# A change to a kernel

A Trainium2 kernel in Tile. Each change is traced through the code before it is run; then its result is given, and at the end why.

## The inputs

From the reference program:

~~~python
D_MODEL = 1024
BATCH = 1
SEQ = 512
DEPTH = 2
GRID_W = 64
CTX_LEN = 256
N_MIXERS = 3
EPS = 1e-6
N_HEADS = 16
N_KV_HEADS = 4
HEAD_DIM = D_MODEL // N_HEADS
Q_PER_KV = N_HEADS // N_KV_HEADS
QKV_DIM = (N_HEADS + 2 * N_KV_HEADS) * HEAD_DIM
ROPE_THETA = 10000.0
Q_BLOCK = 128
POOL_WINDOWS = (2, 4, 8, 16)
POOL_GROUP = D_MODEL // len(POOL_WINDOWS)
SSM_D_INNER = 2 * D_MODEL
SSM_HEAD_DIM = 64
SSM_HEADS = SSM_D_INNER // SSM_HEAD_DIM
SSM_GROUPS = 4
SSM_HPG = SSM_HEADS // SSM_GROUPS
SSM_STATE = 128
SSM_CONV = 4
SSM_CHUNK = 128
SSM_GN = SSM_GROUPS * SSM_STATE
SSM_CONV_DIM = SSM_D_INNER + 2 * SSM_GN
SSM_IN_DIM = SSM_D_INNER + SSM_CONV_DIM + 2 * SSM_HEADS
DT_MIN = 0.001
DT_MAX = 0.1
MOE_GROUPS = 4
MOE_EXPERTS_PER_GROUP = 8
MOE_EXPERTS = MOE_GROUPS * MOE_EXPERTS_PER_GROUP
MOE_TOPK = 2
MOE_HIDDEN = 512
MOE_BLOCK = 256
N_ATTN_LAYERS = (DEPTH + 2) // N_MIXERS
N_POOL_LAYERS = (DEPTH + 1) // N_MIXERS
N_SSM_LAYERS = DEPTH // N_MIXERS
~~~

The reference program's inputs, by name, type and shape:

~~~text
x: float32 [1, 512, 1024]
c: float32 [1, 1024]
ctx: float32 [1, 256, 1024]
c_ctx: float32 [1024]
w_ada: float32 [2, 1024, 6144]
b_ada: float32 [2, 6144]
norm_mix_g: float32 [2, 1024]
norm_ffn_g: float32 [2, 1024]
final_norm_g: float32 [1024]
attn_w_qkv: float32 [1, 1024, 1536]
attn_w_o: float32 [1, 1024, 1024]
attn_q_norm_g: float32 [1, 64]
attn_k_norm_g: float32 [1, 64]
pool_w: float32 [1, 4, 256, 256]
pool_scale: float32 [1, 1024]
ssm_w_in: float32 [0, 1024, 5184]
ssm_conv_w: float32 [0, 4, 3072]
ssm_conv_b: float32 [0, 3072]
ssm_dt_bias: float32 [0, 2, 32]
ssm_a_log: float32 [0, 2, 32]
ssm_d: float32 [0, 2, 32]
ssm_norm_g: float32 [0, 2048]
ssm_w_out: float32 [0, 2048, 1024]
moe_w_router_group: float32 [2, 1024, 4]
moe_w_router_expert: float32 [2, 1024, 32]
moe_w_gate_up: float32 [2, 32, 1024, 1024]
moe_w_down: float32 [2, 32, 512, 1024]
~~~

## The kernel

This version passes the check below. Parts that the changes do not touch are left out, as marked.

~~~python
from collections import deque
from contextlib import ExitStack
import numpy as np
import concourse.bass as bass
import concourse.tile as tile
from concourse import bacc, mybir
from concourse.bass import ds
from concourse.bass_utils import run_bass_kernel_spmd
F32 = mybir.dt.float32
F32R = mybir.dt.float32r
BF16 = mybir.dt.bfloat16
I32 = mybir.dt.int32
# ... lines 13 to 15 left out
PSUM = bass.MemoryType.PSUM
D = 1024
KD = D // 128
SEQ = 512
# ... lines 20 to 23 left out
HD = 64
# ... lines 25 to 28 left out
NE = 32
# ... lines 30 to 36 left out
EPS = 1e-6
BIG = 1e30
S8_SLOTS = 22
RING = 12
ADA_FIRST = 8
ADA_STEPS = (4, 4, 2, 2)
# ... lines 43 to 49 stand in the diff
for _n, _w in (("ident", 128), ("iota", SEQ), ("tcol", NT), ("w8", EPG), ("w4", NG),
               ("edge", 4 * 16), ("tri", 128), ("cos", NT * HD), ("sin", NT * HD)):
    _C[_n] = (_off, _off + _w)
    _off += _w
NCONST = _off
def make_consts():
    c = np.zeros((128, NCONST), np.float32)
# ... lines 57 to 80 left out
class Stream:
# ... lines 82 to 86 left out
    def add(self, src, shape, key=None):
        self.todo.append((src, shape, key))
    def fill(self, limit=None):
        if limit is not None:
            self.limit = limit
        while self.todo and self.out < self.limit:
            src, shape, key = self.todo.popleft()
            t = self.pool.tile(shape, F32, tag="s8", name="wt")
            for z, part in enumerate(src if isinstance(src, list) else [src]):
                self.nc.sync.dma_start(t[:, z] if isinstance(src, list) else t, part)
            self.ready.append((key, t))
            self.out += 1
    def get(self, *key):
        while True:
# ... lines 101 to 104 left out
            self.fill(max(self.limit, self.out + 1))
    def done(self, n=1):
        self.out -= n
        self.fill()
def bcast_rows(ap, n):
    return bass.AP(tensor=ap.tensor, offset=ap.offset, ap=[[0, 128], [1, n]])
# ... lines 111 to 116 left out
class Banks:
    def __init__(self, pool, bufs, names=None):
        self.pool, self.bufs, self.names = pool, bufs, names or {}
    def tile(self, shape, dt, tag=None, name=None, bufs=None):
        tag = self.names.get(tag, tag)
        return self.pool.tile(shape, dt, tag=tag, name=name, bufs=self.bufs[tag])
class Fixed:
    def __init__(self, banks):
        self.tiles = {t: [banks.tile([128, 512], F32, tag=t, name="f" + t) for _ in range(n)] for t, n in banks.bufs.items()}
        self.n = dict.fromkeys(self.tiles, 0)
    def tile(self, shape, dt, tag=None, name=None, bufs=None):
        self.n[tag] += 1
        return self.tiles[tag][self.n[tag] % len(self.tiles[tag])]
class Kernel:
    def __init__(self, tc, a, out, stop=None):
        self.tc, self.nc, self.a, self.out, self.stop = tc, tc.nc, a, out, stop
    def build(self):
        tc, nc, a = self.tc, self.nc, self.a
        with ExitStack() as es:
            self.es = es
            pool = lambda s, name, bufs=1, **k: s.enter_context(tc.tile_pool(name=name, bufs=bufs, **k))
            self.pool = pool
            self.cp = pool(es, "const")
            self.dp = pool(es, "dram", space=bass.MemoryType.DRAM)
            self.sm = pool(es, "small", 2)
            self.s8 = pool(es, "s8", S8_SLOTS)
            es.enter_context(tc.manual_schedule())
            self.load_consts()
            self.plan_stream()
            with ExitStack() as sa:
                self.attention_layer(sa)
            with ExitStack() as sm:
                self.mp = pool(sm, "moe", 1)
# ... lines 150 to 159 stand in the diff
                if self.stop == "pool":
                    return self.dump_x()
                self.route()
                self.final(self.moe(1, self.prepare_final(), self.gained))
    def dump_x(self):
        for j in range(NT):
            self.nc.sync.dma_start(self.out[j * 128:(j + 1) * 128], self.x(j))
    def load_x(self):
        self.xt = [self.big([128, 2, D], F32, "x") for _ in range(2)]
        for j in range(NT):
            self.nc.sync.dma_start(self.x(j), self.a["x"][j * 128:(j + 1) * 128])
    def x(self, j):
        return self.xt[j // 2][:, j % 2]
    def load_consts(self):
# ... lines 174 to 180 left out
        self.xc = self.big([128, NC_, D], F32, "xc")
# ... lines 182 to 191 left out
        self.ones = cp.tile([128, 32], F32, name="ones")
        nc.vector.memset(self.ones, 1.0)
# ... lines 194 to 198 left out
    def gate_biases(self, i, queue):
        for h, m in enumerate((2, 5)):
            queue.dma_start(self.gates[64 * h:64 * h + 64].rearrange("(j c) n -> j c n", c=32)[:, 0],
                              self.a["b_ada"][i, m * D:(m + 1) * D].rearrange("(j n) -> j n", j=2))
# ... lines 203 to 205 left out
    def plan_stream(self):
# ... lines 207 to 232 left out
        def up(i, p):
            if p in ENDS:
                for k in range(KD):
                    st.add([rows2(a["moe_w_gate_up"][i, e], k // 2)[:, k % 2] for e in (2 * p, 2 * p + 1)], [128, 2, D])
                return
            for q in range(4):
                for e in (2 * p, 2 * p + 1):
                    st.add(rows2(a["moe_w_gate_up"][i, e], q), [128, 2, D])
        def down(i, p):
# ... lines 242 to 247 left out
            for q in range(2):
                for e in (2 * p, 2 * p + 1):
                    st.add(rows2(a["moe_w_down"][i, e], q), [128, 2, D])
# ... lines 251 to 270 left out
    def ada_part(self):
# ... lines 272 to 280 left out
        if self.ada_k == 4 * KD:
            self.ada_rows = self.sm.tile([128, 512], F32, name="ada_rows", bufs=1)
            nc.vector.tensor_copy(self.ada_rows, self.ada_ps)
    def ada_sums(self, i, b, other=()):
        nc = self.nc
        acc = self.big([128, 2048], F32, "acc")
        self.acc.append(acc)
        for k in range(KD):
            w = self.st.get("ada", i, b, k)
            for j in range(4):
                q = slice(j * 512, (j + 1) * 512)
                if k in other:
                    nc.scalar.activation(w[:, q] if k else acc[:, q], w[:, q], AF.Copy, scale=self.cond[:, k, 0:1])
                    if k:
                        nc.gpsimd.tensor_tensor(acc[:, q], acc[:, q], w[:, q], op=ALU.add)
                elif k == 0:
                    nc.vector.tensor_scalar(acc[:, q], w[:, q], self.cond[:, k, 0:1], None, op0=ALU.mult)
                else:
                    nc.vector.scalar_tensor_tensor(acc[:, q], w[:, q], self.cond[:, k, 0:1], acc[:, q], op0=ALU.mult, op1=ALU.add)
                if j == 3:
                    self.st.done()
                yield
    def ada_sums2(self, i, b):
        nc = self.nc
        acc = self.big([128, 2048], F32, "acc")
        self.acc.append(acc)
        for k in range(KD):
            w = self.st.get("ada", i, b, k)
            u, v = slice(0, ADA_CUT), slice(ADA_CUT, 2048)
            if k:
                nc.vector.scalar_tensor_tensor(acc[:, u], w[:, u], self.cond[:, k, 0:1], acc[:, u], op0=ALU.mult, op1=ALU.add)
                nc.scalar.activation(w[:, v], w[:, v], AF.Copy, scale=self.cond[:, k, 0:1])
                nc.gpsimd.tensor_tensor(acc[:, v], acc[:, v], w[:, v], op=ALU.add)
            else:
                nc.vector.tensor_scalar(acc[:, u], w[:, u], self.cond[:, k, 0:1], None, op0=ALU.mult)
                nc.scalar.activation(acc[:, v], w[:, v], AF.Copy, scale=self.cond[:, k, 0:1])
            self.st.done()
            yield
    def ada_total(self, i, b, no_dve=False):
        nc = self.nc
        p = self.bank("tr")
        acc = self.acc.popleft()
        for j in range(4):
            nc.tensor.matmul(p[32 * j:32 * j + 32], self.ones, acc[:, j * 512:(j + 1) * 512], start=True, stop=True,
                             tile_position=(0, 32 * j))
        rows = self.sm.tile([128, 512], F32, name="ada_rows", bufs=1)
        (nc.scalar.copy if no_dve else nc.vector.tensor_copy)(rows, p)
        return lambda: self.ada_place(i, b, rows, no_dve=no_dve)
    def ada_some(self, n):
        for _ in range(n):
            k = next(self.ada, None)
# ... lines 332 to 343 left out
    def ada_place(self, i, b, rows, tag="tr", no_dve=False):
# ... lines 345 to 349 left out
        p = self.bank(tag)
# ... lines 351 to 370 left out
    def row_bcast(self, bank, m, g, eng=None):
        nc = self.nc
        for h in range(2):
            j = (0 if m == 2 else 2) + h
            p = bank("tr")
            nc.tensor.matmul(p, self.ident[:, 32 * j:32 * j + 1].to_broadcast([128, 128]), self.gates, start=True, stop=True)
            (nc.scalar.copy if eng is nc.scalar else nc.vector.tensor_copy)(g[:, h * 512:(h + 1) * 512], p)
    def rstd_steps(self, r, ss, first, name):
        nc, sm, n = self.nc, self.sm, r.shape[1]
# ... lines 380 to 389 left out
    def rstd_of(self, ss, n, d, name, fill=None):
        nc, sm = self.nc, self.sm
        v = sm.tile([128, n], F32, name=name + "v")
        nc.vector.tensor_scalar(v, ss, 1.0 / d, EPS, op0=ALU.mult, op1=ALU.add)
        r = sm.tile([128, n], F32, name=name + "r")
        nc.scalar.activation(r, v, AF.Sqrt)
        if fill:
            fill()
        nc.vector.reciprocal(r, r)
        t = sm.tile([128, n], F32, name=name + "t")
        nc.vector.tensor_mul(t, r, r)
        nc.vector.tensor_mul(t, t, v)
        nc.vector.tensor_scalar(t, t, -0.5, 1.5, op0=ALU.mult, op1=ALU.add)
        nc.vector.tensor_mul(r, r, t)
        return r
    def sumsq(self, xs, outs):
        nc = self.nc
        ss = self.sm.tile([128, len(xs)], F32, name="ss")
# ... lines 408 to 415 left out
        return self.s8.tile(shape, dt, tag="s8", name=name)
    def split(self, w, hi, lo, eng=None):
        self.nc.scalar.activation(hi, w, AF.Copy)
        (eng or self.nc.vector).tensor_tensor(lo, w, hi.bitcast(F32), op=ALU.subtract)
    def weight_parts(self, *key, engs=(None,)):
        whl, steps = {}, []
        def step(h, k):
            if k == 0:
                w = self.st.get(*key, h)
                for part in range(2):
                    whl[part, h] = self.big([128, 4, 512], F32R, "whl")
                whl[h] = w
            self.split(whl[h][:, k], whl[0, h][:, k], whl[1, h][:, k], engs[k % len(engs)])
            if k == 3:
                self.st.done()
        return whl, deque(lambda h=h, k=k: step(h, k) for h in range(2) for k in range(4))
# ... lines 432 to 451 left out
    def project(self, s1):
        nc, a, st, pool, sm, ps, ps3 = self.nc, self.a, self.st, self.pool, self.sm, self.ps, self.ps3
# ... lines 454 to 490 left out
        js = (4, 5)
        ss = sm.tile([128, 2], F32, name="ss2")
# ... lines 493 to 509 left out
        def h_make(cond, k):
            tg = f"q{k % 3 + 1}"
            h32 = tp.tile([128, 512], F32, tag=tg, bufs=2, name="h32")
            if cond == 0:
                if k % 4 == 0:
                    for part in range(2):
                        hT[part, k // 4] = self.big([128, 4, SEQ], F32R, "hT")
                hi, lo = (hT[z, k // 4][:, k % 4] for z in range(2))
            else:
                hi, lo = (hT[z, 2][:, k:k + 2].rearrange("p k t -> p (k t)") for z in range(2))
# ... lines 520 to 523 left out
            nc.vector.tensor_copy(hi, h32)
            (nc.vector if k % 4 < 2 else nc.gpsimd).tensor_tensor(lo, h32, hi.bitcast(F32), op=ALU.subtract)
        for k in range(KD):
            h_turn(1, k)
        for _ in range(4 * KD):
            self.ada_part()
        whl, work = self.weight_parts("qkv", 2, engs=(nc.vector, nc.gpsimd))
        js = range(NT)
        ss = sm.tile([128, NT], F32, name="ss4")
        for _ in range(4):
            work.popleft()()
        self.ada_end()
        for part in range(2):
            hT[part, 2] = self.big([128, KD, CTX], F32R, "hTc")
        for z in range(4):
            h_make(1, 2 * z)
            for _ in range((0, 1, 1, 2)[z]):
                work.popleft()()
            if z >= 2:
                square(js, 2 * z - 4, nc.scalar, ss)
                square(js, 2 * z - 3, nc.vector, ss)
        r = self.rstd_of(ss, NT, D, "n4")
        for j, eng in enumerate((nc.scalar, nc.gpsimd, nc.vector, nc.gpsimd)):
            scale(js, j, eng, r)
        heads = lambda z: z.rearrange("p (h d) -> p h d", d=HD)
        def product(ch, j, whl, half=None):
            p = self.ps3.tile([128, 512], F32, tag="mm", name="pmm")
            if j < NT:
                self.matmul3(p, lambda z, k: hT[z, k // 4][:, k % 4, j * 128:(j + 1) * 128], whl, half=half)
            else:
                self.matmul3(p, lambda z, k: hT[z, 2][:, k, (j - NT) * 128:(j - NT + 1) * 128], whl, half=half)
            return p
        def turned(ch, j, p, meanwhile):
            nh, tab = (8, tabs["q"]) if ch < 2 else (NKV, tabs["k"])
            w = nh * HD
            sq = tp.tile([128, 512], F32, tag="q2", name="sq", bufs=2)
# ... lines 560 to 565 left out
            ss = sm.tile([128, nh], F32, name=f"ssh{nh}")
            nc.vector.tensor_reduce(ss, heads(sq[:, :w]), axis=AX, op=ALU.add)
            r = self.rstd_of(ss, nh, HD, f"h{nh}", meanwhile)
            q1 = tp.tile([128, 8, HD], F32, name="q1", bufs=2)[:, :nh]
# ... lines 570 to 573 left out
            q2 = tp.tile([128, 8, HD], F32, name="q2", bufs=2)[:, :nh]
# ... lines 575 to 577 left out
            q3 = tp.tile([128, 8, HD], F32, name="q3", bufs=2)[:, :nh]
            nc.vector.tensor_tensor(q3, q1, tab[:, 0, j][:, None, :].to_broadcast([128, nh, HD]), op=ALU.mult)
            return ch, j, q3, q2
        def parted(ch, j, q3, q2, eng=nc.vector):
# ... lines 582 to 585 left out
            hl = ap.tile([128, 8, 2, HD], F32R, name="hl")
            if eng is nc.gpsimd:
                eng.tensor_copy(hl[:, :, 0], q3)
                eng.tensor_tensor(hl[:, :, 1], q3, hl[:, :, 0].bitcast(F32), op=ALU.subtract)
            elif ch < 2:
                self.split(q3, hl[:, :, 0], hl[:, :, 1])
            else:
                self.split(q3[:, :, None, :].to_broadcast([128, NKV, 2, HD]), hl[:, :NKV], hl[:, NKV:])
            return ch, j, hl
        def place(ch, j, hl):
            tok = slice(j * 128, (j + 1) * 128)
            if self.kT is None:
                self.kT = [self.big([128, 2, NKEY], F32R, "kT") for _ in range(4)]
            if ch < 2 and j == 0:
                self.qT[ch] = [self.big([128, 4, SEQ], F32R, "qT") for _ in range(2)]
            for h4 in range(2):
                pt = self.ps3.tile([128, 512], F32R, tag="tr", name="pqt")
                for h in range(4):
                    nc.tensor.transpose(pt[:, h * 128:(h + 1) * 128], hl[:, 4 * h4 + h].rearrange("p a d -> p (a d)"), ident_r)
                if ch < 2:
                    later.append((self.qT[ch][h4][:, :, tok], pt.rearrange("p (h t) -> p h t", h=4)))
                else:
                    for kp in range(2):
                        later.append((self.kT[2 * kp + h4][:, :, tok],
                                      pt[:, kp * 256:(kp + 1) * 256].rearrange("p (h t) -> p h t", h=2)))
        later = []
        def placed():
            while later:
                nc.scalar.activation(*later.pop(0), AF.Copy)
# ... lines 615 to 628 left out
        def others(n, work):
            def meanwhile():
                if n - 2 in P2:
                    P3[n - 2] = parted(*P2.pop(n - 2))
                if work:
                    work.popleft()()
# ... lines 635 to 638 left out
            if work:
                work.popleft()()
            while P3:
                place(*P3.pop(min(P3)))
# ... lines 643 to 647 left out
        work = deque()
        for n, (ch, j) in enumerate(seq):
            if n in (0, 6, 10):
                while work:
                    work.popleft()()
                whl, (nxt, work) = whl if n == 0 else nxt, self.weight_parts("qkv", 0 if n == 0 else 1) if n < 10 else (None, deque())
            half = {1: lambda: chunks((3, 4, 5), range(3))}.get(n)
            P1[n] = ch, j, product(ch, j, whl, half)
# ... lines 656 to 660 left out
            others(n, work if n != 1 else None)
        N = len(seq)
# ... lines 663 to 665 left out
        hl = parted(*P2.pop(N - 1), nc.gpsimd)
        self.last = lambda: (place(*hl), placed())
        nc.scalar.activation(sm.tile([128, 1], F32, name="warm", bufs=1), self.ones[:, 0:1], AF.Exp)
        self.ada_some(ADA_FIRST)
    def attend(self):
        nc, st, sm, ps, ps3 = self.nc, self.st, self.sm, self.ps, self.ps3
# ... lines 672 to 674 left out
        def scores(n):
            kp, qt, gp, kvl = steps[n]
            P[n] = self.pp.tile([128, 2, NKEY], F32, name="P")
            for g in range(2):
                s = S[n, g] = ps3.tile([128, 1024], F32, tag="S", name="S")
                for n0, n1 in ((0, 512), (512, NKEY)):
                    for part in range(2):
                        nc.tensor.matmul(s[:, n0:n1], self.qT[kp][kvl][:, 2 * gp + g, qt * 128:(qt + 1) * 128],
                                         self.kT[2 * kp + part][:, kvl, n0:n1], start=(part == 0), stop=(part == 1))
                m = mx[n, g] = sm.tile([128, 1], F32, name="mx", bufs=4)
                nc.vector.tensor_reduce(m, s[:, :NKEY], axis=AX, op=ALU.max, negate=True)
        def expo(n):
            _, _, gp, kvl = steps[n]
            if n % 4 == 0:
                total[n // 4] = sm.tile([128, 4, 2], F32, name="total")
# ... lines 690 to 701 left out
        def values(n, cs):
            kp, qt, gp, _ = steps[n]
# ... lines 704 to 710 left out
            if gp == 1 and cs[-1] == NK - 1:
                over.append(n // 4)
        def divided(q):
            kp, qt = divmod(q, NT)
            hl = self.ohl[kp, qt // 2][:, :, :, qt % 2 * 128:(qt % 2 + 1) * 128]
            t = R.pop(q)
            nc.vector.tensor_tensor(t[:, 0], o.pop(q), t[:, 1], op=ALU.mult)
            self.split(t[:, 0].rearrange("p (g t) -> p g t", g=4), hl[:, 0], hl[:, 1], nc.gpsimd)
        def inverse(q):
            s = total.pop(q)
            nc.vector.reciprocal(s, s)
            t = self.ap.tile([128, 2, 512], F32, tag="hl", name="on") if q < 7 else self.pp.tile([128, 2, NKEY], F32, name="P")[:, :, :512]
# ... lines 723 to 726 left out
            r = ps.tile([128, 512], F32, tag=("ada", "o")[q % 2], name="r")
            for g in range(4):
                nc.tensor.transpose(r[:, g * 128:(g + 1) * 128], t[:, 0, g * 128:(g + 1) * 128], self.ident)
            nc.scalar.copy(t[:, 1], r)
        self.ssh = [sm.tile([128, NT], F32, name=f"ssx{h}", bufs=1) for h in range(2)]
        def half_square(j):
# ... lines 733 to 739 stand in the diff
                if n % 8 == 0:
                    self.ohl[n // 16, n // 8 % 2] = self.big([128, 2, 4, SEQ // 2], F32R, "ohl")
                scores(n)
            if n % 4 == 0 and 0 < n <= N:
                inverse(n // 4 - 1)
            if 0 < n <= N:
# ... lines 746 to 748 left out
            if n < N:
                expo(n)
                for _ in range(int(n not in ADA_REST) if n < 24 else 1 + n % 2):
                    next(sums[n // 12])
# ... lines 753 to 767 left out
            if n == N - 9:
                w1, work = self.weight_parts("out", 0, engs=(nc.gpsimd,))
            if N - 9 < n < N:
                st.limit = 2
                work.popleft()()
            if n in ADA_TOTALS:
                place = self.ada_total(*ADA_TOTALS[n])
# ... lines 775 to 782 stand in the diff
            if n == N - 3:
# ... lines 784 to 800 stand in the diff
        self.w2, self.sums = w2, sums[2]
    def norm_attended(self):
        nc, st, sm, mp, pm, w2 = self.nc, self.st, self.sm, self.mp, self.pm, self.w2
        self.norm_begin()
        self.route_begin()
        r, t = [], {}
        n = 0
        def turn(j, h):
            nonlocal n
            p = self.bank("tr")
            for k in range(4):
                nc.tensor.transpose(p[:, k * 128:(k + 1) * 128], self.x(j)[:, (4 * h + k) * 128:(4 * h + k + 1) * 128], self.ident)
            t[j, h] = mp.tile([128, 512], F32, tag="scat" if n % 3 else "aT", name="xT", bufs=2 if n % 3 else 1)
            n += 1
            nc.scalar.copy(t[j, h], p)
        def add(j, p):
            sl = slice(512, 1024)
            u = mp.tile([128, 512], F32, name="act")
            nc.vector.tensor_mul(u, p, self.gw[:, 0, sl])
# ... lines 820 to 839 stand in the diff
        def product(j, ks, p):
# ... lines 841 to 910 stand in the diff
        p = self.ps3.tile([128, 512], F32, tag="S", name="po")
        self.matmul3(p, lambda z, k: self.ohl[k // 4, j // 2][:, z, k % 4, j % 2 * 128:(j % 2 + 1) * 128], whl)
        return p
    def out_add(self, n, j, p):
        nc = self.nc
# ... lines 916 to 922 stand in the diff
        p = self.bank("tr")
        self.wr = lambda k: dst[:, k * (NG + NE):k * (NG + NE) + 128]
        for k in range(KD):
            nc.tensor.matmul(p[:, :128], B[:, k:k + 1].to_broadcast([128, 128]), self.wr(k), start=(k == 0), stop=(k == KD - 1))
        m = p[:, 128:128 + 2 * KD].rearrange("p (z q k) -> p z k q", z=2, k=2)
# ... lines 928 to 934 left out
        self.bw = self.sm.tile([128, NG + NE], F32, name="bw", bufs=1)
# ... lines 936 to 938 left out
    def norm_begin(self):
        self.parts = [[], []]
        self.L = self.sm.tile([128, NT, NG + NE], F32, name="L", bufs=1)
        self.lg = self.bank("lg")
    def norm_high(self, j, r):
        if j % 2 == 0:
            for z in range(2):
                self.parts[z].append(self.big([128, 2, D], F32R, "xnp"))
        hi, lo = (self.parts[z][j // 2][:, j % 2] for z in range(2))
        self.nc.scalar.activation(in_two(hi), by_two(self.x(j)), AF.Copy, scale=r)
        return hi, lo
    def norm_low(self, j, r, hi, lo, k):
        self.nc.vector.scalar_tensor_tensor(in_two(lo)[:, :, k], by_two(self.x(j))[:, :, k], r, in_two(hi.bitcast(F32))[:, :, k],
                                            op0=ALU.mult, op1=ALU.subtract)
    def split_norm(self, j, r, y=None):
        nc = self.nc
        hi, lo = self.norm_high(j, r)
        if y is None:
            for k in range(2):
                self.norm_low(j, r, hi, lo, k)
        else:
            nc.scalar.activation(in_two(y), by_two(self.x(j)), AF.Copy, scale=r)
            nc.gpsimd.tensor_tensor(lo, y, hi.bitcast(F32), op=ALU.subtract)
# ... lines 962 to 982 left out
    def choose(self, js):
        v = self.nc.vector
        n = js.stop - js.start
        b = lambda z, m: z.unsqueeze(len(z.shape)).to_broadcast(list(z.shape) + [m])
        L, og, both, le = self.L[:, js], self.og[:, js], self.both[:, js], self.le[:, js]
        def first(oh, src, best, order, m):
# ... lines 989 to 993 left out
            s = self.best[:, js]
# ... lines 995 to 997 left out
        v.tensor_reduce(self.m4[:, js], G, axis=AX, op=ALU.max)
        first(og, G, self.m4[:, js], self.w4, NG)
# ... lines 1000 to 1002 left out
        for c in range(2):
            top, oh8 = self.top[c][:, js], self.oh8[c][:, js]
            v.tensor_reduce(top, le, axis=AX, op=ALU.max)
            first(oh8, le, top, self.w8, EPG)
            if c == 0:
                v.scalar_tensor_tensor(le, oh8, -BIG, le, op0=ALU.mult, op1=ALU.add)
        two = self.two[:, js]
        v.tensor_add(two, self.oh8[0][:, js], self.oh8[1][:, js])
        self.spread(self.M, two, js)
    def spread(self, to, of, js):
        n = js.stop - js.start
        self.nc.vector.tensor_tensor(to[:, js].rearrange("p j (g e) -> p j g e", g=NG),
                                     of[:, :, None, :].to_broadcast([128, n, NG, EPG]),
                                     self.og[:, js].unsqueeze(3).to_broadcast([128, n, NG, EPG]), op=ALU.mult)
    def rank(self, js):
        nc, pr = self.nc, self.pr
        for j in js:
# ... lines 1020 to 1022 left out
        q = slice(js.start, js.stop)
        flat = lambda z: z.rearrange("p a b -> p (a b)")
        nc.vector.scalar_tensor_tensor(flat(self.rk[:, q]), pr[:, js.start * NE:js.stop * NE], 1.0, flat(self.M[:, q]), op0=ALU.add,
                                       op1=ALU.mult)
    def fullest_of(self):
        nc, pr = self.nc, self.pr
# ... lines 1029 to 1034 stand in the diff
        self.route_begin()
# ... lines 1036 to 1041 stand in the diff
        G, top = self.L[:, :, 0:NG], self.top
        pg = t([NT, NG], "pg")
        v.tensor_tensor(pg, G, self.m4[:, :, None].to_broadcast([128, NT, NG]), op=ALU.subtract)
        nc.scalar.activation(pg, pg, AF.Exp)
        gate = t([NT], "gate")
        v.tensor_reduce(gate, pg, axis=AX, op=ALU.add)
# ... lines 1048 to 1061 left out
    def slots(self):
# ... lines 1063 to 1066 left out
        yield
        pw = pm.tile([128, 512], F32, tag="c", name="pw")
        tmp = t([NT, NE], "tmp")
        for c in range(2):
# ... lines 1071 to 1073 left out
            ro = mp.tile([128, NT, 128], F32R, tag="scat", name="ro", bufs=2)
# ... lines 1075 to 1079 left out
            yield
# ... lines 1081 to 1083 left out
        sl = t([3, NE], "sl")
        v.tensor_copy(sl.rearrange("p a b -> p (a b)"), pw[:, :3 * NE])
        self.sinv, self.sw = t([NPAIR], "sinv"), t([NPAIR], "sw")
        for e in range(2):
            q = slice(64 * e, 64 * e + 64)
            v.tensor_copy(self.sinv[q], sl[q, 0, e::2])
            v.tensor_tensor(self.sw[q], sl[q, 1, e::2], sl[q, 2, e::2], op=ALU.add)
    def gather(self, i, k, OH, n, xe):
        nc, pm = self.nc, self.pm
        p = pm.tile([128, 512], F32, tag="t" if k % 2 else "ga", name="pga")
        z = 0
        for j in range(NT):
            for part in range(2):
                nc.tensor.matmul(p[:, :n], self.parts[part][j // 2][:, j % 2, k * 128:(k + 1) * 128], OH[:, j], start=(z == 0),
                                 stop=(z == 2 * NT - 1))
                z += 1
        self.modulated(i, k, p[:, :n], xe)
    def modulated(self, i, k, p, xe):
        nc = self.nc
        A, B = self.AB2[i][:, :KD], self.AB2[i][:, KD:]
        if k % 2:
            nc.vector.tensor_scalar(xe, p, A[:, k:k + 1], B[:, k:k + 1], op0=ALU.mult, op1=ALU.add)
        else:
            nc.scalar.activation(xe, p, AF.Identity, bias=B[:, k:k + 1], scale=A[:, k:k + 1])
    def up(self, xe, off, weights, after=lambda k: None):
# ... lines 1109 to 1111 left out
        for k in range(KD):
            w = weights(k)
            for h, p in enumerate((pg, pu)):
                for e in range(2):
                    nc.tensor.matmul(p[64 * e:64 * e + 64], xe(k)[:, off + 64 * e:off + 64 * e + 64],
# ... lines 1117 to 1130 left out
    def down(self, aT, weights, w, gf, after=lambda k: None):
        nc, mp, pm = self.nc, self.mp, self.pm
        py = [pm.tile([128, 512], F32, tag="y", name="py") for _ in range(2)]
# ... lines 1134 to 1140 left out
        y = self.big([128, 2, D], F32R, "y")
# ... lines 1142 to 1151 left out
    def scatter(self, inv):
        P = self.mp.tile([128, SEQ], F32R, name="scat", bufs=2)
        self.nc.vector.tensor_scalar(P, self.iota, inv, None, op0=ALU.is_equal)
        return P
    def combine(self, P, y, h, tags=("c",)):
        nc, pm = self.nc, self.pm
        def unit(j):
            p = pm.tile([128, 512], F32, tag=tags[j % len(tags)], name="pc")
            for part in range(2):
                nc.tensor.matmul(p, P[:, j * 128:(j + 1) * 128], y[:, part], start=(part == 0), stop=(part == 1))
# ... lines 1162 to 1164 left out
    def last_down(self, aT, w, gf, inv, after):
        nc, mp, pm, st = self.nc, self.mp, self.pm, self.st
        ss = [self.sm.tile([128, NT], F32, name=f"sq{h}") for h in range(2)]
        P = self.scatter(inv)
        py = [pm.tile([128, 512], F32, tag="y", name="py") for _ in range(2)]
        y = [self.big([128, 2, 512], F32R, "y") for _ in range(2)]
# ... lines 1171 to 1180 left out
        def added(h, then=None):
            ps = [pm.tile([128, 512], F32, tag=t, name="pc") for t in ("c", "g", "c", "u")]
            for part in range(2):
                for j in range(NT):
                    nc.tensor.matmul(ps[j], P[:, j * 128:(j + 1) * 128], y[h][:, part], start=(part == 0), stop=(part == 1))
            for j in range(NT):
                xs = self.x(j)[:, h * 512:(h + 1) * 512]
                nc.vector.tensor_add(xs, xs, ps[j])
                nc.scalar.activation(mp.tile([128, 512], F32, name="act"), xs, AF.Square, accum_out=ss[h][:, j:j + 1])
                if then:
                    then(j)
# ... lines 1192 to 1199 left out
        nc.vector.tensor_scalar(ss[0], ss[0], 1.0 / D, EPS, op0=ALU.mult, op1=ALU.add)
        r = [self.sm.tile([128, 2], F32, name=f"nr{z}") for z in range(2)]
        steps = [self.rstd_steps(r[z], ss[1][:, 2 * z:2 * z + 2], ss[0][:, 2 * z:2 * z + 2], f"n{z}") for z in range(2)]
        def then(j):
            if j == 2:
                next(steps[0])
        added(1, then)
        def norms():
            next(steps[0])
            next(steps[1])
            for z in range(2):
                if z:
                    next(steps[1])
                for j in range(2):
                    yield 2 * z + j, r[z][:, j:j + 1]
        return norms()
    def overflow(self, i, gf):
        nc, tc, mp, a = self.nc, self.tc, self.mp, self.a
        rko = mp.tile([128, NT, NE], F32, name="r_tmp")
        banks, self.pm = self.pm, Fixed(self.pm)
        pm = self.pm
        wts = self.big([128, 2, D], F32, "wo")
        nc.vector.tensor_copy(rko, self.rk)
        n = nc.values_load(self.fullest[0:1, 0:1], min_val=0, max_val=SEQ, skip_runtime_bounds_check_because="a count of tokens")
        with tc.For_i(CAP, n, CAP):
            nc.vector.tensor_scalar(rko, rko, -float(CAP), None, op0=ALU.add)
            whl = self.shares()
            with tc.For_i(0, NPAIR, 1) as p:
# ... lines 1228 to 1237 left out
                OH = mp.tile([128, NT, 128], F32R, tag="scat", name="OHo", bufs=2)
                for j in range(NT):
                    nc.vector.tensor_tensor(OH[:, j].rearrange("p (e s) -> p e s", e=2),
# ... lines 1241 to 1243 left out
                for j in range(NT):
                    nc.tensor.matmul(pw[:, 0:8], OH[:, j], wp[:, j], start=(j == 0), stop=(j == NT - 1))
# ... lines 1246 to 1251 left out
                xe = self.fw[:, 1].rearrange("p (k n) -> p k n", k=KD)
                for k in range(KD):
                    self.gather(i, k, OH, 128, xe[:, k])
# ... lines 1255 to 1258 left out
                act = self.up(lambda k: xe[:, k], 0, lambda k: load("moe_w_gate_up", k))
# ... lines 1260 to 1264 left out
        self.pm = banks
    def one_hot_tile(self, OH, g, j):
        self.nc.vector.tensor_tensor(OH[:, j].rearrange("p (e s) -> p e s", e=4),
                                     self.iota[:, None, 0:CAP].to_broadcast([128, 4, CAP]),
                                     self.rk[:, j, 4 * g:4 * g + 4, None].to_broadcast([128, 4, CAP]), op=ALU.is_equal)
    def one_hot(self, g):
        OH = self.mp.tile([128, NT, 256], F32R, name="OH")
# ... lines 1272 to 1278 stand in the diff
        def gather(g, k):
            if k == 0:
                xe[g] = self.big([128, KD, 256], F32, "xe")
            self.gather(i, k, OH[g], 256, xe[g][:, k])
        self.overflow(i, gf)
        early = self.slots()
        st.fill(RING + 2)
# ... lines 1286 to 1291 left out
                hold[0] = [st.get(), st.get()]
            return hold[0][0][:, k % 2], hold[0][1][:, k % 2]
        def down_weights(k):
            if k % 2 == 0:
                hold[0] = [st.get(), st.get()]
            return hold[0][0][:, k % 2], hold[0][1][:, k % 2]
# ... lines 1298 to 1303 stand in the diff
                st.done(2)
        for k in range(KD if first is None else 0):
            gather(0, k)
        st.limit -= 2
        for p in range(NPAIR):
            g = p // 2
            if p % 2 == 0 and p + 2 < NPAIR:
                OH[g + 1] = self.one_hot(g + 1)
            act = self.up(lambda k: xe[g][:, k], p % 2 * 128, lambda k: up_weights(p, k), after=lambda k: used(p, k))
            for _ in early:
                pass
            turns = [lambda k=k: gather(g + 1, k) for k in range(p % 2 * 4, p % 2 * 4 + 4)] if g + 1 < NPAIR // 2 else []
# ... lines 1316 to 1326 left out
            if p in (NPAIR - 3, NPAIR - 2):
                next(late, None)
            w, inv = self.sw[:, p:p + 1], self.sinv[:, p:p + 1]
            if p == NPAIR - 1:
                nc.scalar.activation(self.sm.tile([128, 1], F32, name="warm", bufs=1), self.rk[:, 0, 0:1], AF.Sqrt)
                return self.last_down(aT, w, gf, inv, then)
# ... lines 1333 to 1335 left out
    def prepare_pool(self):
        nc, a = self.nc, self.a
        gw = self.gw = self.big([128, 2, D], F32, "gw")
        pw = self.pw = self.big([128, 8, 256], F32, "pw")
        nc.sync.dma_start(gw[:, 1, :NWR], a["w_router"][1])
        self.row_load("pool_scale", lambda h: gw[32 * h:32 * h + 1, 0, :512])
        nc.sync.dma_start(pw, a["pool_w"].rearrange("g (k p) n -> p (g k) n", p=128))
        yield
        for h in range(2):
            row = self.gates[32 * h:32 * h + 1]
            nc.gpsimd.tensor_tensor(row, row, gw[32 * h:32 * h + 1, 0, :512], op=ALU.mult)
        self.row_bcast(self.bank, 2, gw[:, 0])
        for g in range(4):
            nc.gpsimd.tensor_tensor(pw[:, 2 * g:2 * g + 2], pw[:, 2 * g:2 * g + 2],
                                    gw[:, 0, None, g * 256:(g + 1) * 256].to_broadcast([128, 2, 256]), op=ALU.mult)
    def scaled(self, norms, outs):
        nc = self.nc
        engs = nc.vector, None, nc.vector, nc.gpsimd
        for j, r in norms:
            if engs[j] is None:
                nc.scalar.activation(outs[j], self.x(j), AF.Copy, scale=r)
            else:
                engs[j].tensor_scalar(outs[j], self.x(j), r, 0.0, op0=ALU.mult, op1=ALU.add)
    def pool_layer(self, norms):
        nc, mp, pm, st, sm, pw = self.nc, self.mp, self.pm, self.st, self.sm, self.pw
        xn = [self.big([128, 2, D], F32, "xn") for _ in range(2)]
        xnj = [xn[j // 2][:, j % 2] for j in range(NT)]
        self.ada_begin(pm, 1, 2, "ga")
        def ada(n):
            for _ in range(4 * n):
                self.ada_part()
        ada(1)
        self.scaled(norms, xnj)
        PAD = 16
# ... lines 1370 to 1381 left out
        def sums(k, ab, eng):
# ... lines 1383 to 1385 left out
            w, lo, hi = 2, 1, SEQ + 2 * PAD
            while w < WINDOWS[g]:
                o = w // 2
                eng.tensor_tensor(other[:, lo + o:hi - o], c[:, lo:hi - 2 * o], c[:, lo + 2 * o:hi], op=ALU.add)
                c, other, w, lo, hi = other, c, 2 * w, lo + o, hi - o
# ... lines 1391 to 1398 left out
        def project(g):
            ps = []
            for jj in range(2):
# ... lines 1402 to 1406 left out
                ps.append(p)
            return g, ps
        ss = sm.tile([128, NT, 4], F32, name="ss16")
        def added(g, ps):
            q = slice(g * 256, (g + 1) * 256)
            for jj in range(2):
                xs = self.xt[jj][:, :, q]
                nc.vector.tensor_add(xs, xs, ps[jj])
                for j in (2 * jj, 2 * jj + 1):
                    junk = mp.tile([128, 256], F32, name="act")
                    nc.scalar.activation(junk, self.x(j)[:, q], AF.Square, accum_out=ss[:, j, g:g + 1])
        xT = []
        def turn(k, tag, eng):
            if not xT:
                xT.extend(self.big([128, 4, 512], F32, "xT") for _ in range(2))
# ... lines 1422 to 1434 left out
        sums(7, ab[7], nc.gpsimd)
        sums(5, ab[5], nc.gpsimd)
        for k in (0, 1):
            sums(k, ab[k], nc.vector)
# ... lines 1439 to 1443 left out
        sums(3, ab[3], nc.gpsimd)
        sums(6, ab[6], nc.vector)
# ... lines 1446 to 1451 left out
        sums(4, ab[4], nc.vector)
# ... lines 1453 to 1456 left out
        sums(2, ab[2], nc.vector)
# ... lines 1458 to 1466 left out
        self.router(1, self.gw[:, 1])
# ... lines 1468 to 1474 left out
        st4 = sm.tile([128, NT], F32, name="ss4")
        nc.vector.tensor_reduce(st4, ss, axis=AX, op=ALU.add)
        r = self.rstd_of(st4, NT, D, "n4")
        y = []
        def parted(j):
            if j % 2 == 0:
                y.append(self.big([128, 2, D], F32, "y"))
# ... lines 1482 to 1488 left out
        st.fill(RING + 1)
        for j in range(1, NT):
            parted(j)
        self.fw = self.gw
        self.row_bcast(self.bank, 5, self.fw[:, 0], nc.scalar)
# ... lines 1494 to 1496 left out
    def prepare_final(self):
        self.gn = self.big([128, D], F32, "gn")
        self.row_load("final_norm_g", lambda h: self.gates[32 * h:32 * h + 1])
        yield
        self.row_bcast(self.bank, 2, self.gn)
    def gained(self):
        self.xg = [self.big([128, 512], F32, "xg") for _ in range(NT)]
        for j in range(NT):
            self.nc.gpsimd.tensor_tensor(self.xg[j], self.x(j)[:, :512], self.gn[:, :512], op=ALU.mult)
    def final(self, norms):
        nc = self.nc
        for j, r in norms:
            o = [self.big([128, 512], F32, "o") for _ in range(2)]
# ... lines 1510 to 1513 left out
def lay_out(inputs):
# ... lines 1515 to 1520 left out
    wo = f("attn_w_o")[0].reshape(2, 2, QPK, HD, D).transpose(1, 3, 0, 2, 4)
    a["attn_w_o"] = np.ascontiguousarray(wo.reshape(128, KD, D))
    wr = np.zeros((2, 128, NWR), np.float32)
# ... lines 1524 to 1542 left out
~~~

## The check

Each version is built for the chip and then run in the instruction-level simulator with its race detector on. The run must end, and the outputs must be finite and agree with the reference within bounds. A version can fail by a data race, a semaphore race, a deadlock, NaN or inf, wrong values, a read of memory that it has not written, or a refusal by the build. The simulator fills memory that was never written with NaN and refuses most reads of bytes that still belong to an earlier tile. Tile gives a tile its slot at its first write; tiles of one tag take their slots in the order in which the code first writes them, while other ready work may be reordered; a deadlock over slots is found when the kernel is built.

## Change 1, to the kernel above

~~~diff
--- before.py
+++ after.py
@@ -43,7 +43,7 @@
 ADA_REST = (0, 1, 4, 8, 12, 16, 19, 23)
 ADA_TOTALS = {12: (0, 2), 24: (1, 0)}
 ADA_CUT = 1024
-ADA_LAST = (0, 4, 8, 8)
+ADA_LAST = (2, 1, 5, 6, 6, 0, 0)
 ENDS = 0, NPAIR - 1
 _C = {}
 _off = 0
@@ -150,10 +150,10 @@
                 self.pm = Banks(pool(sm, "psmoe", 1, space=PSUM),
                                 {"g": 1, "u": 1, "t": 1, "y": 2, "ga": 1, "c": 2}, {"tr": "y", "lg": "ga"})
                 self.bank = lambda tag: self.pm.tile([128, 512], F32, tag=tag, name="pb")
-                xe = self.norm_attended()
+                xe, later = self.norm_attended()
                 if self.stop == "attn":
                     return self.dump_x()
-                norms = self.moe(0, self.prepare_pool(), first=xe)
+                norms = self.moe(0, self.prepare_pool(), first=xe, later=later)
                 if self.stop == "moe0":
                     return self.dump_x()
                 self.pool_layer(norms)
@@ -733,7 +733,7 @@
             o = self.ap.tile([128, 2, 512], F32, tag="hl", name="ot")
             nc.scalar.activation(o[:, 0], self.x(j)[:, :512], AF.Square, accum_out=self.ssh[0][:, j:j + 1])
         N = len(steps)
-        sums = self.ada_sums2(0, 2), self.ada_sums2(1, 0), self.ada_sums(1, 1, (1, 7))
+        sums = self.ada_sums2(0, 2), self.ada_sums2(1, 0), self.ada_sums(1, 1, (1,))
         out = {}
         for n in range(N + 3):
             if n < N:
@@ -775,8 +775,8 @@
             if n - 1 in ADA_TOTALS:
                 place()
             if n == N - 6:
-                self.row = self.dp.tile([2, 512], F32, name="row")
-                for h in range(2):
+                self.row = self.dp.tile([4, 512], F32, name="row")
+                for h in range(4):
                     nc.sync.dma_start(self.row[h:h + 1], self.gates[32 * h:32 * h + 1])
             if n == N - 4:
                 self.prepare_out()
@@ -784,17 +784,18 @@
                 self.prepare_route()
             if n == N - 1:
                 self.load_x()
-                w2, work = self.weight_parts("out", 1, engs=(nc.gpsimd,))
+                w2, work = self.weight_parts("out", 1)
             if n >= N - 1:
                 out[n - N + 1] = self.out_product(n - N + 1, w1)
             if n >= N:
                 self.out_add(0, n - N, out.pop(n - N))
                 half_square(n - N)
-                for _ in range(3):
+                for _ in range(4):
                     if work:
                         work.popleft()()
                 for _ in range(ADA_LAST[n - N]):
                     next(sums[2])
+        nc.scalar.activation(sm.tile([128, 1], F32, name="warm", bufs=1), self.ones[:, 0:1], AF.Sqrt)
         st.fill(8)
         self.out_add(0, 3, out.pop(3))
         half_square(3)
@@ -820,20 +821,21 @@
             nc.vector.tensor_tensor(self.x(j)[:, sl], self.x(j)[:, sl], u, op=ALU.add)
             u = mp.tile([128, 512], F32, name="act")
             nc.scalar.activation(u, self.x(j)[:, sl], AF.Square, accum_out=self.ssh[1][:, j:j + 1])
-        def norm(j):
+        def norm(j, fill=None):
             ss = sm.tile([128, 1], F32, name="ss1")
             nc.vector.tensor_add(ss, self.ssh[0][:, j:j + 1], self.ssh[1][:, j:j + 1])
-            r.append(self.rstd_of(ss, 1, D, f"n1{j}"))
+            r.append(self.rstd_of(ss, 1, D, f"n1{j}", fill))
         OH = mp.tile([128, NT, 256], F32R, name="OH")
-        banks = {}
+        banks, hl = {}, {}
+        low = lambda j, k: self.norm_low(j, r[j], *hl[j], k)
         def zeros(k, tag):
             banks[k] = pm.tile([128, 512], F32, tag=tag, name="pga")
             nc.tensor.matmul(banks[k], self.tri_b[:, 0:1].to_broadcast([128, 128]), self.ones_b[:, 0:1].to_broadcast([128, 512]),
                              start=True, stop=False)
-        def gather(k, js):
+        def gather(k, js, parts=range(2)):
             for z in range(2):
                 for j in js:
-                    for part in range(2):
+                    for part in parts:
                         nc.tensor.matmul(banks[k][:, z * 256:(z + 1) * 256],
                                          self.parts[part][j // 2][:, j % 2, (k + z) * 128:(k + z + 1) * 128], OH[:, j], start=False,
                                          stop=(z == 1 and j == NT - 1 and part == 1))
@@ -841,70 +843,80 @@
             self.matmul3(p, lambda z, k: self.ohl[k // 4, j // 2][:, z, k % 4, j % 2 * 128:(j % 2 + 1) * 128], w2, ks)
         for j in range(NT):
             p = pm.tile([128, 512], F32, tag="gu"[j % 2], name="po")
-            product(j, range(KD // 2), p)
+            cut = 4 if j == 1 else 3
+            product(j, range(cut), p)
             if j:
                 turn(j - 1, 1)
                 for h in range(2):
                     self.logits(j - 1, h, t.pop((j - 1, h)))
             turn(j, 0)
             if j:
+                hl[j - 1] = self.norm_high(j - 1, r[j - 1])
                 self.add_shift(j - 1, r[j - 1])
-                hl = self.norm_high(j - 1, r[j - 1])
             if j > 1:
                 self.choose(slice(0, 2) if j == 2 else slice(2, 3))
-            product(j, range(KD // 2, KD), p)
+            product(j, range(cut, KD), p)
             add(j, p)
             if j == 1:
                 st.fill(10)
             if j < NT - 1:
-                norm(j)
+                norm(j, (lambda: low(j - 1, 0)) if j else None)
                 if j:
-                    for k in range(2):
-                        self.norm_low(j - 1, r[j - 1], *hl, k)
-            if j == 0:
-                for _ in range(ADA_LAST[3]):
-                    next(self.sums)
+                    low(j - 1, 1)
+            for _ in range(ADA_LAST[3 + j]):
+                next(self.sums)
         st.fill(12)
+        self.fw = self.gw
+        self.row_spread(1, self.fw[:, 0])
         self.rank(range(3))
         self.logits(3, 0, t.pop((3, 0)))
+        zeros(4, "c")
+        zeros(6, "c")
         turn(3, 1)
-        norm(3)
-        for z in range(3):
+        for z in range(2):
             self.one_hot_tile(OH, 0, z)
-        for k in range(2):
-            self.norm_low(2, r[2], *hl, k)
-        zeros(4, "c")
-        gather(4, range(3))
+        norm(3, lambda: low(2, 0))
+        gather(4, range(2))
         self.logits(3, 1, t.pop((3, 1)))
+        hl[3] = self.norm_high(3, r[3])
+        low(2, 1)
+        self.one_hot_tile(OH, 0, 2)
         self.add_shift(3, r[3])
-        hi, lo = self.norm_high(3, r[3])
         self.choose(slice(3, 4))
-        zeros(6, "c")
         zeros(0, "g")
         zeros(2, "u")
         for k in (6, 0, 2):
-            gather(k, range(3))
-        self.fw = self.gw
-        self.row_bcast(self.bank, 5, self.fw[:, 0], nc.scalar)
-        self.norm_low(3, r[3], hi, lo, 0)
+            gather(k, range(2))
+        for k in (4, 6, 0, 2):
+            gather(k, range(2, 3))
+        low(3, 0)
         self.rank(range(3, 4))
         self.one_hot_tile(OH, 0, 3)
-        self.norm_low(3, r[3], hi, lo, 1)
         self.fullest_of()
+        low(3, 1)
+        self.spread_two()
         xe = self.big([128, KD, 256], F32, "xe")
         for k in range(0, KD, 2):
-            gather(k, range(3, 4))
+            gather(k, range(3, 4), (0,))
+        for k in range(0, KD, 2):
+            gather(k, range(3, 4), (1,))
             for z in range(2):
                 self.modulated(0, k + z, banks[k][:, z * 256:(z + 1) * 256], xe[:, k + z])
-        self.gate_biases(1, nc.scalar)
-        self.ada_total(1, 1, True)()
-        return xe
+        def later():
+            self.gate_biases(1, nc.scalar)
+            place = self.ada_total(1, 1, True)
+            yield
+            place()
+            yield
+        return xe, later()
     def bank(self, tag):
         return self.ps3.tile([128, 512], F32, tag=tag, name="pb")
     def prepare_out(self):
         self.gw = self.big([128, 2, D], F32, "gw")
-        self.nc.sync.dma_start(self.gw[:, 0], bass.AP(tensor=self.row.tensor, offset=self.row.offset, ap=[[0, 128], [1, D]]))
+        self.row_spread(0, self.gw[:, 0])
         self.nc.sync.dma_start(self.gw[:, 1, :NWR], self.a["w_router"][0])
+    def row_spread(self, n, to):
+        self.nc.sync.dma_start(to, bass.AP(tensor=self.row.tensor, offset=self.row.offset + n * D, ap=[[0, 128], [1, D]]))
     def prepare_route(self):
         self.router(0, self.gw[:, 1])
     def out_product(self, j, whl):
@@ -916,7 +928,7 @@
         sl = slice(n * 512, (n + 1) * 512)
         t = self.ap.tile([128, 2, 512], F32, tag="hl", name="ot")[:, 0]
         nc.vector.tensor_mul(t, p, self.gw[:, 0, sl])
-        nc.gpsimd.tensor_tensor(self.x(j)[:, sl], self.x(j)[:, sl], t, op=ALU.add)
+        nc.vector.tensor_tensor(self.x(j)[:, sl], self.x(j)[:, sl], t, op=ALU.add)
     def router(self, i, dst):
         nc = self.nc
         A, B = self.AB[i, 4, 0], self.AB[i, 3, 0]
@@ -1029,6 +1041,7 @@
         for z in range(NT):
             nc.tensor.matmul(pr[:, NT * NE:(NT + 1) * NE], self.ones_b, self.M[:, z], start=(z == 0), stop=(z == NT - 1))
         nc.vector.tensor_reduce(self.fullest, pr[:, NT * NE:(NT + 1) * NE], axis=AX, op=ALU.max)
+    def spread_two(self):
         for c in range(2):
             self.spread(self.oh[c], self.oh8[c], slice(0, NT))
     def route(self):
@@ -1036,6 +1049,7 @@
         self.choose(slice(0, NT))
         self.rank(range(NT))
         self.fullest_of()
+        self.spread_two()
     def shares(self):
         nc, mp, v = self.nc, self.mp, self.nc.vector
         t = lambda shape, name, dt=F32: mp.tile([128] + shape, dt, name="r_" + name)
@@ -1272,7 +1286,7 @@
         for j in range(NT):
             self.one_hot_tile(OH, g, j)
         return OH
-    def moe(self, i, late, then=lambda: None, first=None):
+    def moe(self, i, late, then=lambda: None, first=None, later=iter(())):
         nc, st = self.nc, self.st
         gf = self.fw[:, 0]
         xe, OH = ({0: first}, {}) if first is not None else ({}, {0: self.one_hot(0)})
@@ -1298,6 +1312,8 @@
         def used(p, k):
             if p == 0:
                 next(early, None)
+                if k in (4, 6):
+                    next(later, None)
             if p in ENDS:
                 st.done()
             elif k % 2:
~~~

### Trace

1. Hunks in the diff's order.
- `ADA_LAST`: seven counts instead of four, for the third sum generator (`acc` and stream tiles, tag "s8").
- `build`: takes `later` from `norm_attended` and hands it to `moe(0)`.
- `sums`: `other` becomes `(1,)`, so k=7 runs on Vector.
- `self.row`: DRAM tile of 4 rows instead of 2, four DMAs from `gates`.
- n ≥ N-1: `w2` split on Vector, 4 work steps a turn, a Sqrt "warm".
- `norm_attended`: `norm` with fill, `cut` 4 or 3, `hl` a dict, gathers split by part, row 5 spread by DMA, `gate_biases`/`ada_total` moved into `later()`.
- `prepare_out`/`row_spread`: DRAM broadcast at `n * D`.
- `out_add`: add moved to Vector.
- `fullest_of`/`spread_two`: split, called also in `route`.
- `moe`/`used`: `next(later)` at p=0, k=4 and 6.

2. Does the step count of `ada_sums(1, 1, ...)` still come to 32? It yields 4 times for each of 8 k. N is 32 (2 kp, 4 qt, 2 gp, 2 kvl). For n = 24..31 the count is `1 + n % 2`, which gives 12. The turns n-N = 0, 1, 2 take 2+1+5 = 8. The j loop takes `ADA_LAST[3 + j]` = 6, 6, 0, 0, so 12. The total is 32. The eighth `st.done()` precedes the last yield, and index 3+3 = 6 is the last of seven. This closes.

3. Are rows 2 and 3 of `self.row` the layer's second gate? `row_bcast` takes j=2,3 for m=5, which is partitions 64 and 96, and the DMAs copy `self.gates[32 * h:32 * h + 1]` for h=2,3. Block (0, 2) of 2048 columns covers m=4,5. Its total is at n=12 and its place at n=13, before n = 26. `row_spread(1, ...)` reads elements 1024..2047 of a tile of 4·512 = 2048. The destination `gw[:, 0]` was last read by `add(3, p)`, which stands earlier, so Tile orders the write behind it. In bounds, written first, closed.

4. `w2`: 8 steps, with 4 a turn for three turns, all popped by n=N+1. `engs` defaults to `(None,)`, and `split` turns None into Vector, with SBUF operands. In `out_add`, the operands of the add moved to Vector are both SBUF. `spread_two` is called after `fullest_of` in both places, and its inputs `oh8`, `og` are set by `choose`. These close.

5. Are the gathers in `norm_attended` complete? For banks 4, 6, 0, 2: `zeros` opens each bank with start, tokens j=0,1 follow, then j=2, then j=3 part 0, then j=3 part 1 with stop. `low(2, 0)` and `low(2, 1)` precede the j=2 gather, and `low(3, 0)`, `low(3, 1)` precede part 1 of j=3. `norm(j, fill)` calls `low(j - 1, 0)`, for which `r[j - 1]` and `hl[j - 1]` exist. Every share is added once. This closes.

6. Does `cut = 3` at j=3 exhaust "s8"? `norm_high(2)` writes one new `xnp` tile, `hi`, between the two parts of `product(3, ...)`. Live 8 KiB slots: `ohl` 2, `w2` 4, `xt` 2, `gw` 1, `acc` 1, `xnp` 3 and stream 10 (`st.fill(10)`), so 23 against `S8_SLOTS = 22`. With a cut of 4 the tiles `w2[.,0]` and `ohl[0,1]` would have had their last reader already, giving 20. Is it a cycle? The missing slot comes free with `product(3, range(3, 8))` on TensorE. That needs `w2`, `ohl` and its own PSUM bank, and nothing that `norm_high(2)` writes; the ScalarE copies of `turn(3, 0)` stand before `norm_high(2)`. So ScalarE waits and TensorE goes on. This is a stall without a cycle.

7. `later()` is a generator, so `gate_biases` and `self.ada_total(1, 1, True)` run only when `used` reaches p=0, k=4. What does that hold? `ada_total` does `acc = self.acc.popleft()` and reads it with four matmuls. That `acc` is `self.big([128, 2048], F32, "acc")`, 2048·4 = 8192 bytes, one "s8" slot by the line `return self.s8.tile(shape, dt, tag="s8", name=name)`. Formerly its last reader came at the end of `norm_attended`. Now it comes after `self.overflow(i, gf)`, which stands in `moe` before the pair loop.

8. Slots at the entry to `overflow` with i=0:
- `xt`: 2 (read by the combines later).
- `gw`, now `fw`: 1.
- `self.parts`, `xnp`: 2 per pair of j, so 4 (read by every later gather).
- `xe`, [128, 8, 256] fp32: 1, read by the first `up`.
- `acc`: 1, read by `later`.
- Stream: `st.fill(12)` sets the limit to 12, and the first pair alone queues 8 gate/up tiles with more pairs behind, so 12 are out. None is taken before the pair loop.
Sum: 2+1+4+1+1+12 = 21. `ohl` and `w2` are free after `product(3, ...)`.

9. What does `overflow` ask for? `wts = self.big([128, 2, D], F32, "wo")` takes slot 22. It is loaded inside the loops. The loop body goes through `up`, and its weighted results need the expert's down product. The printed `down` makes `y = self.big([128, 2, D], F32R, "y")`, 2·1024·4 = 8192 bytes, a 23rd slot. The call lies in the left-out lines 1260 to 1264, but `y` is the only evident source of the expert's rows there. Under the old order the sum is 20 + `wo` + `y` = 22, exactly `S8_SLOTS`. After the loops `st.fill(RING + 2)` gives 8 + 14 = 22 again, so the old budget leaves no spare slot for a held `acc`.

10. Can one of the 22 come free while `y` waits, as in step 6? `acc` is released by matmuls behind the `For_i` loops. `xe` and the stream tiles are read first by `up` and `down` of p=0, also behind the loops. `xnp` and `gw` are read inside them and after. Under `tc.manual_schedule()` the instructions behind the dynamic loops cannot be moved into the body or ahead of it, so no reader behind them that would release a slot can go before `y`'s first write. Unlike step 6, this is a real cycle: `y` waits for a slot, the slot waits for code after the loop, and the loop waits for `y`. The loop is built whatever its runtime count is.

11. The remaining places. After the loops, 9 + 14 = 23 at `st.fill(RING + 2)` would only delay one stream DMA until the first `st.done()`. `ada_total` and `ada_place` in `used` take bank "tr", mapped to "y", which has two buffers and is taken by `down` only later. `gate_biases(1)` overwrites `gates` after the DMAs into `self.row`. None fails earlier.

12. The fault is the delayed release of `acc` across `overflow`, with 23 slots wanted of 22. It holds on every schedule and is met when the kernel is built, before any value exists. The one uncertainty is the unseen call of `down` in `overflow`, which the old exact total of 22 supports. The forecast is a deadlock over slots in pool "s8".

Verdict before the run: it deadlocks (chance of passing: 8 in 100).

### Result

The version deadlocked.

~~~text
DeadlockException: Deadlock detected!
Tile wo_3720 (needed by I-3729, BassTileLoopBlock from kernel.py::1238) is waiting for a slot of tag 's8' of pool 's8' (bufs=22); only 21 of that tag's slots are held (by acc_2566, gw_2809, wt_3198, wt_3201, wt_3204, wt_3207, wt_3210, wt_3300, wt_3361, wt_3364, wt_3383, wt_3389, wt_3552, wt_3554, x_2988, x_2989, xe_3686, xnp_3340, xnp_3341, xnp_3511, xnp_3512), but this control-flow block can't start until as many are free as its body uses.
If the tiles on a line above must be live at the same time, raise bufs= for their tag or give some of them another tag.
  line 1556, in kernel: nc = program(a)
[cut]
~~~

## Trying a fix

Steps 7 to 10 found it: `acc_2566` is among the 21 held "s8" slots of 22, and `wo_3720` waits because the block at I-3729 needs all its slots free first. A repair can let `ada_total` read `acc` before `overflow`, while only `place()` stays deferred.

~~~diff
--- before.py
+++ after.py
@@ -903,7 +903,7 @@
             for z in range(2):
                 self.modulated(0, k + z, banks[k][:, z * 256:(z + 1) * 256], xe[:, k + z])
+        self.gate_biases(1, nc.scalar)
+        place = self.ada_total(1, 1, True)
         def later():
-            self.gate_biases(1, nc.scalar)
-            place = self.ada_total(1, 1, True)
             yield
             place()
~~~

The four matmuls release `acc` ahead of the loops, so 20 slots are held and `wo` and `y` likely make 22, as before the change. The later `st.fill(RING + 2)` also totals 22. `ada_rows` now lives across the loops in its own tag of pool "small". The remaining risks are `ada_place`, partly left out, taking a "y" bank inside `up` of the first pair, and values or a deadlock that the build error hid. These look small. Chance of passing: 81 in 100.

The patched version passed the check.

The run confirms that the build and the check pass once `ada_total` precedes `overflow`; the patched version was not run on a chip. It cures the fault and gives up the delay of `gate_biases` and of `ada_total`. "only `place()` stays deferred" asks too much: `gate_biases` holds no "s8" slot and could have stayed in `later()`. That `y` is the second tile rests on left-out lines.

## Why change 1 failed

The deciding rule comes from the message: a control-flow block "can't start until as many are free as its body uses". One slot of 22 was free and did not suffice, so the body uses more than one. Under `tc.manual_schedule()`, a slot whose last reader stands behind the block cannot count as free at its entry. Before the change `ada_total` ran at the end of `norm_attended`, so `acc` had been read before the loops.

On a chip. The build stops while the instructions are being ordered, so no program exists and nothing reaches a chip.

The trace in hindsight. Steps 7 to 9 decided it: `acc` held across `overflow`, 21 slots taken, `wo` and `y` wanted.

Step 10 is inexact in "`y` waits for a slot, the slot waits for code after the loop, and the loop waits for `y`": the build stopped earlier, with `wo` waiting at the entry of the loop block and slot 22 still free. Step 9's "takes slot 22" is inexact for the same reason. The dependence on `acc` is the same.

Step 9's second slot rested on a left-out call; the message confirms that the body needs more than one but does not name `y`. Step 6's stall without a cycle is consistent with the message, which stops only at the overflow block. Step 11's 23 at `st.fill(RING + 2)` was not reached; the patched version does not hold `acc` there.

To carry over. When a change defers a tile's last reader past a dynamic loop or another control-flow block whose body uses no more tiles of that tag than `bufs`, count the slots of its tag held at the block's entry and add the body's tiles that do not hold a slot yet; the block starts only when as many are free as it adds.
